# A change to a kernel

A Trainium2 kernel in Tile for eight cores. Each change is traced through the code before it is run; then its result is given, and at the end why.

## The inputs

From the reference program:

~~~python
D_MODEL = 1024
BATCH = 1
SEQ = 512
DEPTH = 2
N_A_LAYERS = DEPTH // 2
N_B_LAYERS = DEPTH - N_A_LAYERS
HEAD_DIM = 64
N_FOX_HEADS = 12
FOX_WIDTH = N_FOX_HEADS * HEAD_DIM
N_DIFF_HEADS = 6
DIFF_QK_WIDTH = N_DIFF_HEADS * 2 * HEAD_DIM
DIFF_V_WIDTH = N_DIFF_HEADS * 2 * HEAD_DIM
N_MEM = 256
N_MEM_HEADS = 4
MEM_WIDTH = N_MEM_HEADS * HEAD_DIM
MIX_WIDTH = FOX_WIDTH + MEM_WIDTH
A_IN_WIDTH = 3 * FOX_WIDTH + N_FOX_HEADS + MEM_WIDTH
B_IN_WIDTH = DIFF_QK_WIDTH + MEM_WIDTH
SHARED_KV_WIDTH = DIFF_QK_WIDTH + DIFF_V_WIDTH
D_FF = -(-8 * D_MODEL // (3 * 256)) * 256
BLOCK_Q = 128
ROPE_THETA = 10000.0
NORM_EPS = 1e-6
kernel_name = "yoco_fox_diffattn_hybrid"
_drawn_inputs = setup_float32
def setup_float32(seed: int = 0) -> dict:
    key = jax.random.key(0)
    ks = jax.random.split(key, 20)
    def nrm(k, shape, fan_in):
        return jax.random.normal(k, shape, jnp.float32) * (fan_in ** -0.5)
    def gain(k, shape):
        return 1.0 + 0.02 * jax.random.normal(k, shape, jnp.float32)
    return {
        "x": jax.random.normal(ks[0], (BATCH, SEQ, D_MODEL), jnp.float32),
        "mem": jax.random.normal(ks[1], (BATCH, N_MEM, D_MODEL), jnp.float32),
        "attn_norm_g": gain(ks[2], (DEPTH, D_MODEL)),
        "mem_norm_g": gain(ks[3], (DEPTH, D_MODEL)),
        "w_mem_kv": nrm(ks[4], (DEPTH, D_MODEL, 2 * MEM_WIDTH), D_MODEL),
        "w_out": nrm(ks[5], (DEPTH, MIX_WIDTH, D_MODEL), MIX_WIDTH),
        "ffn_norm_g": gain(ks[6], (DEPTH, D_MODEL)),
        "w_gate_up": nrm(ks[7], (DEPTH, D_MODEL, 2 * D_FF), D_MODEL),
        "w_down": nrm(ks[8], (DEPTH, D_FF, D_MODEL), D_FF),
        "a_w_in": nrm(ks[9], (N_A_LAYERS, D_MODEL, A_IN_WIDTH), D_MODEL),
        "a_b_f": jax.random.uniform(ks[10], (N_A_LAYERS, N_FOX_HEADS), jnp.float32, 1.0, 4.0),
        "b_w_in": nrm(ks[11], (N_B_LAYERS, D_MODEL, B_IN_WIDTH), D_MODEL),
        "b_lambda_q1": 0.1 * jax.random.normal(ks[12], (N_B_LAYERS, HEAD_DIM), jnp.float32),
        "b_lambda_k1": 0.1 * jax.random.normal(ks[13], (N_B_LAYERS, HEAD_DIM), jnp.float32),
        "b_lambda_q2": 0.1 * jax.random.normal(ks[14], (N_B_LAYERS, HEAD_DIM), jnp.float32),
        "b_lambda_k2": 0.1 * jax.random.normal(ks[15], (N_B_LAYERS, HEAD_DIM), jnp.float32),
        "b_subln_g": gain(ks[16], (N_B_LAYERS, 2 * HEAD_DIM)),
        "kv_norm_g": gain(ks[17], (D_MODEL,)),
        "w_kv_shared": nrm(ks[18], (D_MODEL, SHARED_KV_WIDTH), D_MODEL),
        "final_norm_g": gain(ks[19], (D_MODEL,)),
    }
def setup_float32(seed=0):
    import zlib
    import numpy as np
    out = dict(_drawn_inputs(seed))
    spreads = {}
    factors = {'attn_norm_g': 3.397,
     'mem_norm_g': 8.0,
     'b_lambda_q2': 200.0,
     'b_subln_g': 100.36,
     'kv_norm_g': 4.323,
     'final_norm_g': 22.816,
     'ffn_norm_g': 3.648,
     'b_lambda_q1': 2.736}
    for name, (base, spread) in spreads.items():
        noise = np.random.default_rng([zlib.crc32(name.encode()), seed]).standard_normal(out[name].shape)
        drawn = base * np.exp(spread * noise) if base else spread * noise
        out[name] = jnp.asarray(drawn.astype(out[name].dtype))
    for name, factor in factors.items():
        out[name] = (out[name] * factor).astype(out[name].dtype)
    return out
def setup_inputs():
    return {k: jnp.asarray(v).astype(jnp.bfloat16) for k, v in setup_float32(0).items()}
~~~

## The kernel

This version passes the check below. Parts that the changes do not touch are left out, as marked.

~~~python
import math
import numpy as np
import ml_dtypes
from concourse import mybir
import concourse.bass as bass
BF = mybir.dt.bfloat16
HF = mybir.dt.float16
F32 = mybir.dt.float32
ALU = mybir.AluOpType
ACT = mybir.ActivationFunctionType
AX = mybir.AxisListType
ds = bass.ds
# ... lines 13 to 15 left out
NEG = -1e30
def input_shard_spec():
    return {"x": (None, ("core_a", "core_b", "hbm"), None)}
def _consts():
    bf = ml_dtypes.bfloat16
    ident = np.eye(128, dtype=np.float32)
    perm = np.zeros((128, 128), np.float32)
    for i in range(128):
        perm[i ^ 32, i] = 1.0
    q = np.arange(128)
    tri = np.where(q[:, None] >= q[None, :], 0.0, NEG).astype(np.float32)
    uo = np.where(q[:, None] <= q[None, :], 1.0, 0.0).astype(np.float32)
    cb = np.concatenate([ident, perm, tri, uo], axis=1).astype(bf)
    msk = np.zeros((2, 128, 256), np.float32)
# ... lines 30 to 52 stand in the diff
    p_ = pid // 2
    own = p_ * 3 + e_ * 2
    sh = p_ * 3 + 1
    ET = mybir.EngineType
    from contextlib import ExitStack
    with ExitStack() as st:
        cp = st.enter_context(tc.sbuf_pool(name="cp", bufs=1))
        wk = st.enter_context(tc.sbuf_pool(name="wk", bufs=2))
        pp = st.enter_context(tc.psum_pool(name="pp", bufs=8))
        st.enter_context(tc.manual_schedule(engines={ET.PE, ET.SP, ET.Activation, ET.DVE, ET.Pool}))
        def ps(shape=(128, 512), dt=F32):
            return pp.tile(list(shape), dt, name="ps", tag="ps")
        def sb(shape, dt, name, **kw):
            return cp.tile(list(shape), dt, name=name, **kw)
        def load(dst, src, eng=None):
            return (eng or nc.sync).dma_start(out=dst, in_=src)
        def wcols(dst, w, off, n):
            return load(dst, w[:, ds(off, n)].rearrange("(k p) c -> p k c", p=128))
        def gate(dma, inst):
            tc.add_manual_dep(dma.ins, inst.ins.name, mybir.DependencyInfo(mybir.DependencyClass.Sync, mybir.DependencyReason.DATA),
                              reason="loads leave the DMA queues to the exchanges")
        x = ins["x"][0]
        wa = ins["a_w_in"][0]
        xo = sb([64, 1024], BF, "xo")
        load(xo[:], x[:, :])
        cb = sb([128, 512], BF, "cb")
        load(cb[:, 0:128], cb_d[:, 0:128])
        gr0 = sb([8, 128], BF, "gr0")
        load(gr0[:], ins["attn_norm_g"][0].rearrange("(a b) -> a b", b=128))
        S.preload_act_table_set("natural_log_exp_and_others")
        bfb = sb([128, 12], BF, "bfb")
        load(bfb[:], ins["a_b_f"][0:1, :].to_broadcast([128, 12]), nc.scalar)
        ident, perm, tri, upper = cb[:, 0:128], cb[:, 128:256], cb[:, 256:384], cb[:, 384:512]
        WV = sb([128, 8, 140], BF, "WVa")
        WK = sb([128, 8, 128], BF, "WKa")
# ... lines 88 to 96 stand in the diff
        V.memset(wz[:], 0.0)
        ones = sb([128, 128], BF, "ones")
# ... lines 99 to 113 stand in the diff
            for _ in range(n):
                T.matmul(o[:, 0:cols], wz[:, 0:128], wz[:, 0:cols], start=True, stop=True)
        def rstd_of(dst, ms):
            S.activation(dst, ms, ACT.Ln, bias=epst[0:dst.shape[0], :])
            return S.activation(dst, dst, ACT.Exp, scale=-0.5)
        AL = "R p S f -> S p R f"
        XT = [sb([128, 4, 2, 8, 64], HF, "XT0", tag="X0")]
        hT = sb([128, 2, 4, 8, 64], HF, "hT", tag="X1")
        RB = [sb([128, 8, 64], F32, f"RB{i}") for i in range(4)]
        RSt = [sb([128, 4, 8, 2, 64], HF, "RS0", tag="RS")]
        warm(3)
        ssx = sb([64, 2], F32, "ssx")
        jk = [wk.tile([64, 512], BF, name=f"jk{i}", tag="b512", bufs=6) for i in range(2)]
        S.activation(jk[0][:], xo[:, 0:512], ACT.Square, scale=1.0 / 32, accum_out=ssx[:, 0:1])
# ... lines 128 to 134 stand in the diff
        rstd_of(rx[:], rx[:])
        V.tensor_copy(g0[:], g0p[:])
        xh = sb([64, 1024], HF, "xh")
        V.tensor_scalar(xh[:], xo[:], rx[:], None, ALU.mult)
        pt = ps((128, 8, 64), HF)
        for k in range(8):
            T.transpose(pt[:, k, :], xh[:, k * 128:(k + 1) * 128], id16[0:64, 0:64])
        hs = sb([128, 2, 4, 64], HF, "hs")
        with tc.collective(replica_groups=G8, shared_outs=[hT[:]], sems=2) as cc:
            for h in range(2):
                hsi = V.tensor_tensor(hs[:, h], pt[:, 4 * h:4 * h + 4, :], g0[:, 4 * h:4 * h + 4].unsqueeze(2).to_broadcast([128, 4, 64]), ALU.mult)
                i0 = cc.remote_dma_broadcast_einops(hT[:, h], hs[:, h], remote_sem=cc.sems[h], repeat="R p k f -> S p k R f")
# ... lines 147 to 152 stand in the diff
        for i, n in enumerate(("attn_norm_g", "mem_norm_g", "ffn_norm_g")):
# ... lines 154 to 161 stand in the diff
        wcols(WV[:, :, 64:128], wa, sh * 64 + 1536, 64)
        WMK = [sb([128, 8, 128], BF, f"wmk{l}") for l in range(2)]
        WM = sb([128, 8, 64], BF, "WMa")
        def load_wmk(l):
            wcols(WMK[l][:, :, 0:64], ins["w_mem_kv"][l], p_ * 64, 64)
            wcols(WMK[l][:, :, 64:128], ins["w_mem_kv"][l], p_ * 64 + 256, 64)
        load_wmk(0)
        wcols(WM[:], wa, p_ * 64 + 2316, 64)
        load_wmk(1)
        WOa = sb([128, 8, 1024], BF, "WOa", tag="WO")
        wo = ins["w_out"][0]
        wo12 = wo[0:768, :].rearrange("(p m d) c -> m d p c", m=3, d=64)
        for h in range(2):
            load(WOa[0:64, 4 * h:4 * h + 4:2, :], wo12[0, :, 2 * h:2 * h + 2, :])
            load(WOa[0:64, 4 * h + 1:4 * h + 4:2, :], wo12[2, :, 2 * h:2 * h + 2, :])
            load(WOa[64:128, 2 * h:2 * h + 2, :], wo12[1, :, 2 * h:2 * h + 2, :])
            load(WOa[64:128, 4 + 2 * h:6 + 2 * h, :], wo[768 + 128 * h:896 + 128 * h, :].rearrange("(t p) c -> p t c", p=64))
        MJ = (128, 128, 96)
        GU = [sb([128, 8, 704], BF, f"GU{l}") for l in range(2)]
        WD = [sb([128, 3, 1024], BF, f"WD{l}") for l in range(2)]
        def load_gu(l, ks=(0, 4)):
            w = ins["w_gate_up"][l]
            return [load(GU[l][:, k:k + 4, 352 * h:352 * h + 352],
                         w[128 * k:128 * k + 512, ds(pid * 352 + 2816 * h, 352)].rearrange("(k p) c -> p k c", p=128))
                    for k in ks for h in range(2)]
        def load_wd(l):
            w = ins["w_down"][l]
            load(WD[l][:, 0:2, :], w[ds(pid * 352, 256), :].rearrange("(j p) c -> p j c", p=128))
            load(WD[l][0:96, 2, :], w[ds(pid * 352 + 256, 96), :])
        load_gu(0)
        wb, wkv = ins["b_w_in"][0], ins["w_kv_shared"]
        WKb = sb([128, 8, 128], BF, "WKb")
        WQb = sb([128, 8, 128], BF, "WQb")
        WMb = sb([128, 8, 64], BF, "WMb")
        WVb = sb([128, 8, 256], BF, "WVb")
        CR = sb([128, 512], F32, "CR")
        SR = sb([128, 512], F32, "SR")
        def load_b():
            first = wcols(WVb[:, :, 0:128], wkv, (own // 2) * 128 + 768, 128)
            wcols(WVb[:, :, 128:256], wkv, (sh // 2) * 128 + 768, 128)
            wcols(WKb[:, :, 0:64], wkv, own * 64, 64)
            wcols(WKb[:, :, 64:128], wkv, sh * 64, 64)
            wcols(WQb[:, :, 0:64], wb, own * 64, 64)
            wcols(WQb[:, :, 64:128], wb, sh * 64, 64)
            wcols(WMb[:], wb, p_ * 64 + 768, 64)
            return first
        sg = sb([128, 1], BF, "sg")
        lam4 = sb([128, 4, 64], BF, "lam4")
        def load_small():
# ... lines 211 to 213 left out
            for i, n in enumerate(("b_lambda_q1", "b_lambda_k1", "b_lambda_q2", "b_lambda_k2")):
                load(lam4[:, i, :], ins[n][0:1, :].to_broadcast([128, 64]))
        WOb = None
        def load_wob():
            wo1 = ins["w_out"][1]
            first = None
            for h in range(6):
                d = load(WOb[:, h, :], wo1[128 * h:128 * h + 128, :])
                first = first or d
            for h in range(2):
                load(WOb[64 * h:64 * h + 64, 6:8, :], wo1[768 + 128 * h:896 + 128 * h, :].rearrange("(t p) c -> p t c", p=64))
            return first
        def bcast_rows(rs, n):
            o = ps((n, 128 * len(rs)))
            for t, r in enumerate(rs):
                d = wk.tile([128, 128], F32, name="d32", bufs=2)
                V.tensor_scalar(d[:], ident, r[:], None, ALU.mult)
                T.matmul(o[:, 128 * t:128 * t + 128], ones32[:, 0:n], d[:], start=True, stop=True)
            return o
        MT = sb([128, 8, 256], BF, "MT")
        rm = []
        def tr8(src, idn, dt):
            pt = ps((128, 8, 128), dt)
            for k in range(8):
                T.transpose(pt[:, k, :], src[:, k * 128:(k + 1) * 128], idn)
            return pt
        def pre_mem_t(t):
            pt = tr8(mn[:, t, :], ident, BF)
            d = MT[:, :, 128 * t:128 * t + 128]
            junk = wk.tile([128, 1024], BF, name="junk", bufs=2)
            ss = wk.tile([128, 1], F32, name="ss", bufs=2)
            r_ = sb([128, 1], F32, f"rm{t}")
            if t:
                S.copy(d, pt[:])
                V.scalar_tensor_tensor(junk[:], mn[:, t, :], 1.0 / 1024, mn[:, t, :], ALU.mult, ALU.mult, accum_out=ss[:])
            else:
                V.tensor_copy(d, pt[:])
                S.activation(junk[:], mn[:, t, :], ACT.Square, scale=1.0 / 32, accum_out=ss[:])
            rstd_of(r_[:], ss[:])
# ... lines 253 to 259 stand in the diff
        kps, fps = ps((128, 8, 64)), ps((128, 4, 12))
        for h in range(2):
            for t in range(4):
                for k in range(4 * h, 4 * h + 4):
                    T.matmul(fps[:, t, :], hk(k)[:, 2 * t:2 * t + 2, :], WV[:, k, 128:140],
# ... lines 265 to 361 stand in the diff
            for i in range(n + 2):
                if i < n:
                    if tiles[i].pre:
                        tiles[i].pre()
                    st_max(tiles[i])
                if i + 1 < n:
                    st_scores(tiles[i + 1])
                if i < n:
                    st_exp(tiles[i])
                if 0 <= i - 1 < n:
                    st_av(tiles[i - 1], i)
        Tile_.pre = None
        YO = sb([64, 8, 64], HF, "YO")
        YS = sb([128, 8, 2, 32], HF, "YS")
        def evac_sh(dst):
            f = lambda ap: ap.rearrange("p (b i) -> p b i", i=32)
            return lambda y, s, eng: eng.tensor_tensor(dst, f(y), f(s), ALU.mult)
# ... lines 379 to 392 stand in the diff
            gps = ps((128, 64), BF)
            T.transpose(gps[:], gr[:], ident[0:64, 0:64])
            V.tensor_copy(gall[:], gps[:])
# ... lines 396 to 406 stand in the diff
            P.tensor_copy(wkh[:], w32[:])
            P.tensor_tensor(wkl[:], w32[:], wkh[:], ALU.subtract)
            fold(WMK[0], "m0", P, slice(64, 128))
            fold(WMK[1], "m1", P)
        def fold(w, g, eng=P, cols=slice(None)):
            g_ = gq if g == "q" else gall
            o = 0 if g == "q" else GI[g]
            h = w[:].bitcast(HF)
            n = w[:, 0, cols].shape[1]
            eng.tensor_tensor(h[:, :, cols], w[:, :, cols], g_[:, o:o + 8].unsqueeze(2).to_broadcast([128, 8, n]), ALU.mult)
            return h
# ... lines 418 to 447 stand in the diff
            kp = ps((64, 256))
            memk_mm(1, kp, [WMK[1][:].bitcast(HF)], range(8))
            memk_end(1, kp)
# ... lines 451 to 474 stand in the diff
        tl[5].pre = lambda: pre_memk0(1)
        attention(tl)
        Z = sb([128, 8, 64], HF, "Z")
        xoT = sb([128, 8, 64], BF, "xoT")
        def gather_piece(cc, sem, j, pcs, resid, xf, xb, XT_, ssp, goff, tag):
            xfj = xf[:, 2 * j:2 * j + 2, :]
            if goff is None:
                V.tensor_tensor(xb[:, j], pcs, resid, ALU.add)
            else:
                V.tensor_tensor(xfj, pcs, resid, ALU.add)
                V.tensor_tensor(xb[:, j], xfj, gall[:, goff + 2 * j:goff + 2 * j + 2].unsqueeze(2).to_broadcast([128, 2, 64]), ALU.mult)
            inc = cc.remote_dma_broadcast_einops(XT_[:, j], xb[:, j], remote_sem=sem, repeat="R p k f -> S p k R f")
            cc.wait_inc(sem, inc, acquire=[XT_[:, j]])
            if goff is None:
                V.tensor_tensor(xfj, pcs, resid, ALU.add)
            sq = wk.tile([128, 2, 64], BF, name="sq", bufs=4)
            S.activation(sq[:], xfj, ACT.Square)
            return sq
        def ss_piece(ssp, sq, j):
            for k in range(2):
                T.matmul(ssp[:], ones, sq[:, k, :], start=(j + k == 0), stop=(j == 3 and k == 1))
        last_r = [None]
        def rstd_send(cc, sem, ssp, RB_, name):
            ra = sb([128, 64], F32, name)
            last_r[0] = rstd_of(ra[:], ssp[:])
            inc = cc.remote_dma_broadcast_einops(RB_[:], ra[:], remote_sem=sem, repeat="R p f -> S p R f")
            cc.wait_inc(sem, inc, acquire=[RB_[:]])
        def residual_and_gather(cc, sems, name, wout, resid, XT_, RB_, goff):
            xf = sb([128, 8, 64], F32, f"{name}f", tag="xf", bufs=2)
            xb = sb([128, 4, 2, 64], HF, f"{name}b", tag="xb", bufs=2)
            ssp = ps((128, 64))
            sqs = []
            for j in range(4):
                o = wout(j)
                sqs.append(gather_piece(cc, sems[j], j, o[:], resid[:, 2 * j:2 * j + 2, :], xf, xb, XT_, ssp, goff, name))
# ... lines 510 to 514 left out
        def ffn(cc, sems, l, name, XT_, RB_, resid, XTn, RBn, goff, mid=None, fill=lambda j, h: None):
# ... lines 516 to 572 left out
            def reduce_piece(j):
# ... lines 574 to 578 left out
                sqs.append(gather_piece(cc, sems[4 + j], j, o[:], resid[:, 2 * j:2 * j + 2, :], xf, xb, XTn, ssp[0], goff, name))
# ... lines 580 to 616 left out
        with tc.collective(replica_groups=G8, shared_outs=[Z[:], XT[0][:], RB[0][:]], sems=7) as cc:
            i2 = cc.remote_dma_broadcast_einops(Z[0:64], YO[:], remote_sem=cc.sems[1], rearrange=AL)
            cc.wait_inc(cc.sems[1], i2, acquire=[Z[0:64]])
            i1 = cc.remote_dma_broadcast_einops(Z[64:128].rearrange("p (t r) f -> p t (r f)", t=2), YS[64:128], remote_sem=cc.sems[0],
# ... lines 621 to 635 left out
        bp = {}
        def proj_b(j, half):
            if not bp:
                bp["k"], bp["q"], bp["m"] = ps((128, 8, 64)), ps((128, 8, 64)), ps((64, 8, 32))
                bp["v"] = [ps((128, 2, 256)) for _ in range(2)]
            X = XT[1]
            for w, o in ((WKbh, bp["k"]), (WQbh, bp["q"])) if half == 0 else ():
                for k in (2 * j, 2 * j + 1):
                    T.matmul(o[:], w[:, k, :], X[:, j, k % 2], start=(k == 0), stop=(k == 7))
            if half == 0:
                return
            for k in (2 * j, 2 * j + 1):
                T.matmul(bp["m"][:], WMbh[:, k, :], X[:, j, k % 2, :, ds(e_ * 32, 32)], start=(k == 0), stop=(k == 7))
            for k in (2 * j, 2 * j + 1):
                for t in range(4):
                    T.matmul(bp["v"][t // 2][:, t % 2, :], X[:, j, k % 2, 2 * t:2 * t + 2, :], WVbh[:, k, :],
                             start=(k == 0 and t % 2 == 0), stop=(k == 7), skip_group_check=True)
        with tc.collective(replica_groups=G8, shared_outs=[XT[1][:], RB[1][:], RSt[0][:]], sems=9) as cc:
            x2f = ffn(cc, cc.sems, 0, "x2", XT[0], RB[0], x1f, XT[1], RB[1], None, mid=fold_v, fill=proj_b)
        R2 = RB[1]
        WOb = sb([128, 8, 1024], BF, "WOb", tag="WO")
# ... lines 657 to 661 left out
        P.tensor_tensor(lt[:], lv[:, :, 0, :], lv[:, :, 1, :], ALU.mult)
        ls = sb([128, 2], F32, "ls")
        V.tensor_reduce(ls[:], lt[:], AX.X, ALU.add)
        S.activation(ls[:], ls[:], ACT.Exp)
        nlam = sb([128, 1], F32, "nlam")
        V.tensor_tensor(nlam[:], ls[:, 1:2], ls[:, 0:1], ALU.subtract)
        V.tensor_scalar(nlam[:], nlam[:], -LAMBDA_INIT, None, ALU.add)
        sgf = sb([128, 1], F32, "sgf")
        V.tensor_scalar(sgf[:], sg[:], 1.0 - LAMBDA_INIT, None, ALU.mult)
        R2f = R2[:].rearrange("p r f -> p (r f)")
        def cols_of(R_, name):
            Rf = R_[:].rearrange("p r f -> p (r f)")
            rcp = ps((128, 4))
            for t in range(4):
                T.matmul(rcp[:, t:t + 1], Rf[0:1, 128 * t:128 * t + 128], one1[:], start=True, stop=True)
# ... lines 677 to 686 stand in the diff
            rf = raw[:].rearrange("p a b -> p (a b)")
            t1 = wk.tile([128, 512], HF, name="t1", tag="b512", bufs=6)
            V.tensor_tensor(t1[:], rf, CR[:], ALU.mult)
            t2 = wk.tile([128, 512], HF, name="t2", tag="b512", bufs=6)
            V.tensor_tensor(t2[:], rf, SR[:], ALU.mult)
            rot = ps()
# ... lines 693 to 702 stand in the diff
                S.activation(Vb[:, t, :], bp["v"][t // 2][:, t % 2, :], ACT.Copy, scale=RC[:, t:t + 1])
# ... lines 704 to 723 stand in the diff
        ZO = sb([128, 8, 64], HF, "ZO")
        ZS = sb([128, 4, 64], HF, "ZS")
        ZM = sb([64, 4, 64], HF, "ZM")
        with tc.collective(replica_groups=G8, shared_outs=[ZO[:], ZS[:], ZM[:], XT[2][:], RB[2][:]], sems=8) as cc:
            i0 = cc.remote_dma_broadcast_einops(ZM[:].rearrange("p r f -> p (r f)"), YMb[:], remote_sem=cc.sems[0], rearrange="R p S i -> S p (R i)")
            cc.wait_inc(cc.sems[0], i0, acquire=[ZM[:]])
            i1 = cc.remote_dma_broadcast_einops(ZS[:].rearrange("p r f -> p (r f)"), YSb[:], remote_sem=cc.sems[1], rearrange="R p S i -> S p (R i)")
            cc.wait_inc(cc.sems[1], i1, acquire=[ZS[:]])
            i2 = cc.remote_dma_broadcast_einops(ZO[:], YOb[:], remote_sem=cc.sems[2], rearrange=AL)
            cc.wait_inc(cc.sems[2], i2, acquire=[ZO[:]])
            ZM2 = sb([128, 2, 64], HF, "ZM2")
# ... lines 735 to 737 left out
            for j in range(4):
                o = ps((128, 2, 64))
                for mm in range(2):
                    m = 2 * j + mm
                    for t in range(2):
                        T.matmul(o[:, mm, :], WOb[:, 6 + t, 128 * m:128 * m + 128], ZM2[:, t, :], start=(mm + t == 0), stop=False, skip_group_check=True)
                wob.append(o)
            warm(4)
# ... lines 746 to 749 left out
            for u in range(2):
                V.scalar_tensor_tensor(ydv[:, u, 0, :], zs[:, u, 0, :], nlam[:], zo[:, u, 0, :], ALU.mult, ALU.add)
                V.scalar_tensor_tensor(ydv[:, u, 1, :], zo[:, u, 2, :], nlam[:], zo[:, u, 1, :], ALU.mult, ALU.add)
                V.scalar_tensor_tensor(ydv[:, u, 2, :], zo[:, u, 3, :], nlam[:], zs[:, u, 1, :], ALU.mult, ALU.add)
            YN = sb([128, 6, 64], HF, "YN")
            ysb = sb([128, 6, 64], BF, "ysb")
            yr = sb([128, 6, 64], F32, "yr")
            hv = [slice(0, 3), slice(3, 6)]
# ... lines 758 to 791 left out
~~~

## The check

Each version is built for the chip and then run in the instruction-level simulator with its race detector on. The run must end, and the outputs must be finite and agree with the reference within bounds. A version can fail by a data race, a semaphore race, a deadlock, NaN or inf, wrong values, a read of memory that it has not written, or a refusal by the build. The simulator fills memory that was never written with NaN and refuses most reads of bytes that still belong to an earlier tile. Tile gives a tile its slot at its first write; tiles of one tag take their slots in the order in which the code first writes them, while other ready work may be reordered; a deadlock over slots is found when the kernel is built.

## Change 1, to the kernel above

~~~diff
--- before.py
+++ after.py
@@ -30,23 +30,17 @@
     for e in range(2):
         rows = 64 * (q // 32) + 32 * e + (q % 32)
         msk[e] = np.where(rows[:, None] >= np.arange(256)[None, :], 0.0, NEG)
-    sel = np.zeros((8, 76, 256), np.float32)
-    for c in range(8):
-        p, e = c // 2, c % 2
-        for o in (0, 64):
-            sel[c, o + 3 * p + 2 * e, :128] = 1.0
-            sel[c, o + 3 * p + 1, 128:] = 1.0
     inv = np.power(10000.0, -np.arange(32, dtype=np.float64) * (2.0 / 64))
     ang = np.arange(512, dtype=np.float64)[None, :] * inv[np.arange(128) % 32][:, None]
     sgn = np.where((np.arange(128) % 64) < 32, -1.0, 1.0)[:, None]
     rope = np.concatenate([np.cos(ang), np.sin(ang) * -sgn], axis=1).astype(np.float32)
-    return cb, msk.astype(bf), sel.astype(bf), rope
+    return cb, msk.astype(bf), rope
 def kernel(tc, ins, outs):
     nc = tc.nc
     V, S, T, P = nc.vector, nc.scalar, nc.tensor, nc.gpsimd
     out = outs[0]
-    cb_d, msk_d, sel_d, rope_d = [
-        nc.inline_tensor(a, name=n) for a, n in zip(_consts(), ("cst_cb", "cst_msk", "cst_sel", "cst_rope"))
+    cb_d, msk_d, rope_d = [
+        nc.inline_tensor(a, name=n) for a, n in zip(_consts(), ("cst_cb", "cst_msk", "cst_rope"))
     ]
     pid = nc.partition_id()
     e_ = pid % 2
@@ -88,9 +82,9 @@
         WQ = sb([128, 8, 128], BF, "WQa")
         load(WV[:, :, 128:140], wa[:, 2304:2316].rearrange("(k p) c -> p k c", p=128))
         mn = sb([128, 2, 1024], BF, "mn")
-        load(mn[:], ins["mem"][0].rearrange("(t p) c -> p t c", p=128))
         wcols(WK[:, :, 0:64], wa, own * 64 + 768, 64)
         wcols(WK[:, :, 64:128], wa, sh * 64 + 768, 64)
+        load(mn[:, 0, :], ins["mem"][0, 0:128, :])
         epst = sb([128, 1], F32, "epst")
         V.memset(epst[:], EPS)
         wz = sb([128, 512], BF, "wz")
@@ -99,15 +93,32 @@
         V.memset(ones[:], 1.0 / 1024)
         one512 = sb([128, 384], BF, "one512")
         P.memset(one512[:], 1.0)
-        ones32 = sb([128, 64], F32, "ones32")
+        ones32 = sb([128, 128], F32, "ones32")
         P.memset(ones32[:], 1.0)
         one1 = sb([1, 1], F32, "one1")
         P.memset(one1[:], 1.0)
-        crow = sb([76, 512], HF, "crow")
-        P.memset(crow[:], 0.0)
         id16 = sb([128, 128], HF, "id16")
         ones16 = sb([128, 128], HF, "ones16")
         P.memset(ones16[:], 1.0)
+        lo_row = sb([128, 1], F32, "lo_row")
+        P.tensor_tensor(lo_row[:], ident[:, 1:2], ident[:, 65:66], ALU.add)
+        def ext(n, name, hi, one=None, c=None):
+            t = sb([128, n], HF, name)
+            o = 0 if hi else 64
+            P.memset(t[o:o + 64, :], 0.0)
+            if c is not None:
+                P.memset(t[o:o + 2, :], c)
+            if one is not None:
+                P.memset(t[o + 32:o + 33, :], one)
+            return t
+        nlx = sb([128, 4, 2, 64], HF, "nlx")
+        nly = sb([128, 4, 2, 64], HF, "nly")
+        P.memset(nlx[:], 0.0)
+        P.memset(nly[:], 0.0)
+        KXo, KXs = ext(512, "KXo", False, 1.0), ext(512, "KXs", True, 1.0)
+        QXo, QXs = ext(512, "QXo", False, c=-1.0), ext(256, "QXs", True, c=-1.0)
+        VaX = sb([128, 4, 4, 64], HF, "VaX")
+        P.memset(VaX[:], 1.0)
         P.tensor_copy(id16[:], ident)
         def warm(n, cols=512):
             o = ps()
@@ -128,7 +139,6 @@
         V.scalar_tensor_tensor(jk[1][:], xo[:, 512:1024], 1.0 / 1024, xo[:, 512:1024], ALU.mult, ALU.mult, accum_out=ssx[:, 1:2])
         g0p = ps((128, 8), BF)
         T.transpose(g0p[:], gr0[:], ident[0:8, 0:8])
-        warm(4)
         g0 = sb([128, 8], F32, "g0")
         rx = sb([64, 1], F32, "rx")
         V.tensor_tensor(rx[:], ssx[:, 0:1], ssx[:, 1:2], ALU.add)
@@ -147,6 +157,7 @@
                 cc.wait_inc(cc.sems[h], i0, acquire=[hT[:, h]])
         gate(wcols(WQ[:, :, 0:64], wa, own * 64, 64), hsi)
         wcols(WQ[:, :, 64:128], wa, sh * 64, 64)
+        load(mn[:, 1, :], ins["mem"][0, 128:256, :])
         load(cb[:, 128:512], cb_d[:, 128:512])
         gr = sb([64, 128], BF, "gr")
         GI = dict(a0=0, a1=8, m0=16, m1=24, f0=32, f1=40, kv=48, fin=56)
@@ -154,8 +165,6 @@
             load(gr[16 * i:16 * i + 16, :], ins[n][:, :].rearrange("l (a b) -> (l a) b", b=128))
         for i, n in enumerate(("kv_norm_g", "final_norm_g")):
             load(gr[48 + 8 * i:56 + 8 * i, :], ins[n][:].rearrange("(a b) -> a b", b=128))
-        sel = sb([76, 256], BF, "sel")
-        load(sel[:], sel_d[ds(pid, 1), :, :].rearrange("a p c -> p (a c)"))
         msk = sb([128, 256], BF, "msk")
         load(msk[:], msk_d[ds(e_, 1), :, :].rearrange("a p c -> p (a c)"))
         wcols(WV[:, :, 0:64], wa, own * 64 + 1536, 64)
@@ -253,7 +262,6 @@
             rm.append(r_)
         warm(1)
         pre_mem_t(0)
-        pre_mem_t(1)
         warm(4)
         def hk(k):
             return hT[:, k // 4, k % 4]
@@ -265,97 +273,105 @@
                              start=(k == 0 and t == 0), stop=(k == 7), skip_group_check=True)
             for k in range(4 * h, 4 * h + 4):
                 T.matmul(kps[:], WK[:, k, :], hk(k), start=(k == 0), stop=(k == 7))
-        zf = sb([128, 4, 12], F32, "zf")
-        V.tensor_tensor(zf[:], fps[:], bfb[:].unsqueeze(1).to_broadcast([128, 4, 12]), ALU.add)
-        az = sb([128, 48], F32, "az")
-        zff = zf[:].rearrange("p a b -> p (a b)")
-        S.activation(az[:], zff, ACT.Abs)
+        zf = sb([128, 4, 2, 2], F32, "zf")
+        for g, hd in enumerate((sh, own)):
+            V.tensor_tensor(zf[:, :, g, :], fps[:, :, ds(hd, 1)].to_broadcast([128, 4, 2]),
+                            bfb[:, ds(hd, 1)].unsqueeze(1).to_broadcast([128, 4, 2]), ALU.add)
+        az = sb([128, 4, 2, 2], F32, "az")
+        S.activation(az[:], zf[:], ACT.Abs)
         S.activation(az[:], az[:], ACT.Exp, scale=-1.0)
         S.activation(az[:], az[:], ACT.Ln, bias=1.0)
-        zm = sb([128, 48], F32, "zm")
-        V.tensor_scalar(zm[:], zff, -1.0, 0.0, ALU.mult, ALU.max)
-        KTa = sb([128, 512], HF, "KTa")
-        S.copy(KTa[:], kps[:].rearrange("p a b -> p (a b)"))
-        nlf = sb([128, 48], F32, "nlf")
+        zm = sb([128, 4, 2, 2], F32, "zm")
+        V.tensor_scalar(zm[:], zf[:], -1.0, 0.0, ALU.mult, ALU.max)
+        S.copy(KXo[0:64, :], kps[0:64].rearrange("p a b -> p (a b)"))
+        V.tensor_copy(KXs[64:128, :], kps[64:128].rearrange("p a b -> p (a b)"))
+        nlf = sb([128, 4, 2, 2], F32, "nlf")
         V.tensor_tensor(nlf[:], zm[:], az[:], ALU.add)
-        nlh = sb([128, 4, 12], HF, "nlh")
-        nhf = nlh[:].rearrange("p a b -> p (a b)")
-        V.tensor_copy(nhf, nlf[:])
-        nll = sb([128, 4, 12], HF, "nll")
-        V.tensor_tensor(nll[:].rearrange("p a b -> p (a b)"), nlf[:], nhf, ALU.subtract)
-        ncs = ps((12, 512))
-        for b in range(4):
-            for i, w in enumerate((nlh, nll)):
-                T.matmul(ncs[:, 128 * b:128 * b + 128], w[:, b, :], upper, start=(b == 0 and i == 0), stop=(b == 3 and i == 1), skip_group_check=True)
-                if b < 3:
-                    T.matmul(ncs[:, 128 * b + 128:512], w[:, b, :], one512[:, 0:384 - 128 * b], start=False, stop=False, skip_group_check=True)
+        V.tensor_copy(nlx[:, :, :, 0:2], nlf[:])
+        V.tensor_tensor(nly[:, :, :, 0:2], nlf[:], nlx[:, :, :, 0:2], ALU.subtract)
         def proj(w, n, rhs_of, N=512, shape=None):
             o = ps((n, N) if shape is None else shape)
             for k in range(8):
-                T.matmul(o[:], w[:, k, 0:n], rhs_of(k), start=(k == 0), stop=(k == 7))
+                T.matmul(o[:], w(k), rhs_of(k), start=(k == 0), stop=(k == 7))
             return o
-        qps = proj(WQ, 128, hk, shape=(128, 8, 64))
-        S.copy(crow[0:12, :], ncs[:])
-        V.tensor_tensor(crow[64:76, :], ncs[:], crow[0:12, :], ALU.subtract)
-        QOa = sb([64, 512], HF, "QOa")
-        V.tensor_scalar(QOa[:], qps[0:64].rearrange("p a b -> p (a b)"), 0.125, None, ALU.mult)
-        QSa = sb([128, 8, 32], HF, "QSa")
-        V.tensor_scalar(QSa[64:128], qps[64:128, :, ds(e_ * 32, 32)], 0.125, None, ALU.mult)
-        Va = sb([128, 4, 128], HF, "Va")
+        qps = proj(lambda k: WQ[:, k, :], 128, hk, shape=(128, 8, 64))
+        ncs = ps()
+        for b in range(4):
+            for i, w in enumerate((nlx, nly)):
+                l = w[:, b].rearrange("p a b -> p (a b)")
+                T.matmul(ncs[:, 128 * b:128 * b + 128], l, upper, start=(b == 0 and i == 0), stop=(b == 3 and i == 1), skip_group_check=True)
+                if b < 3:
+                    T.matmul(ncs[:, 128 * b + 128:512], l, one512[:, 0:384 - 128 * b], start=False, stop=False, skip_group_check=True)
+        S.activation(QXo[0:64, :], qps[0:64].rearrange("p a b -> p (a b)"), ACT.Copy, scale=0.125)
+        V.tensor_scalar(QXs[64:128].rearrange("p (b i) -> p b i", i=32), qps[64:128, :, ds(e_ * 32, 32)], 0.125, None, ALU.mult)
+        hx = sb([128, 512], HF, "hx")
+        S.copy(hx[:], ncs[:])
+        V.scalar_tensor_tensor(KXo[64:66, :], hx[64:66, :], lo_row[64:66, :], ncs[64:66, :], ALU.mult, ALU.subtract)
+        def pre_sh():
+            V.scalar_tensor_tensor(KXs[0:2, :], hx[0:2, :], lo_row[0:2, :], ncs[0:2, :], ALU.mult, ALU.subtract)
         def v_tile(t):
-            v = ps((128, 128))
+            v = ps((128, 2, 64))
             for k in range(8):
                 T.matmul(v[:], hk(k)[:, 2 * t:2 * t + 2, :], WV[:, k, 0:128], start=(k == 0), stop=(k == 7))
-            S.copy(Va[:, t, :], v[:])
+            S.copy(VaX[:, t, 0:4:3, :], v[:])
         def sub32(ap):
             return ap.rearrange("p (b s) -> p b s", s=64)[:, :, ds(e_ * 32, 32)]
         class Tile_:
             pass
-        def mk_tile(q, kT, nk, biases, vof, dv, part0, evac):
+        def mk_tile(pairs, cols, nk, masks, vof, dv, mrow, evac):
             a = Tile_()
-            a.q, a.kT, a.nk, a.biases, a.vof, a.dv, a.p0, a.evac = q, kT, nk, biases, vof, dv, part0, evac
+            a.pairs = [(q[:, cols], k[:, 0:nk]) for q, k in pairs]
+            a.mdst = pairs[-1][0][mrow:mrow + 1, cols]
+            a.nk, a.masks, a.vof, a.dv, a.mrow, a.evac = nk, masks, vof, dv, mrow, evac
             return a
         def st_scores(a):
             nk = a.nk
             a.s = s = ps()
-            T.matmul(s[:, 0:nk], a.q, a.kT, start=True, stop=not a.biases)
-            for i, (l, r, c0) in enumerate(a.biases):
-                T.matmul(s[:, c0:nk], l, r, start=False, stop=(i == len(a.biases) - 1))
-            a.t = t = ps()
-            for b in range(nk // 128):
-                o = t[:, 128 * b:128 * b + 128]
-                T.matmul(o, a.kT[:, 128 * b:128 * b + 128], a.q, start=(b == 0), stop=False, skip_group_check=True)
-                for l, r, c0 in a.biases:
+            mm = [(q, k, 0) for q, k in a.pairs] + a.masks
+            for i, (l, r, c0) in enumerate(mm):
+                T.matmul(s[:, c0:nk], l, r, start=(i == 0), stop=(i == len(mm) - 1))
+            a.t = ps()
+            a.started = False
+            st_t(a, [(q, k, 0) for q, k in a.pairs[:-1]] + a.masks, False)
+        def st_t(a, mm, last):
+            nb = a.nk // 128
+            for b in range(nb):
+                for l, r, c0 in mm:
                     c = 128 * b - c0
                     if c >= 0:
-                        T.matmul(o, r[:, c:c + 128], l, start=False, stop=False, skip_group_check=True)
+                        T.matmul(a.t[:, 128 * b:128 * b + 128], r[:, c:c + 128], l, start=not a.started,
+                                 stop=last and b == nb - 1, skip_group_check=True)
+                        a.started = True
         def st_max(a):
-            a.nm = wk.tile([128, 1], F32, name="nm", bufs=6)
-            V.tensor_reduce(a.nm[:], a.s[:, 0:a.nk], AX.X, ALU.max, negate=True)
-            a.dg = wk.tile([128, 128], HF, name="dg", bufs=4)
-            V.tensor_scalar(a.dg[:], id16[:], a.nm[:], None, ALU.mult)
+            nm = wk.tile([128, 1], HF, name="nm", bufs=6)
+            V.tensor_reduce(nm[:], a.s[:, 0:a.nk], AX.X, ALU.max, negate=True)
+            mt = ps((128, 128))[a.mrow:a.mrow + 1, :]
+            T.matmul(mt, nm[:], id16[:], start=True, stop=True)
+            V.tensor_copy(a.mdst, mt)
         def st_exp(a):
-            nk = a.nk
-            T.matmul(a.t[:, 0:nk], ones16[:], a.dg[:].unsqueeze(1).to_broadcast([128, nk // 128, 128]), start=False, stop=True,
-                     skip_group_check=True)
+            st_t(a, [(a.pairs[-1][0], a.pairs[-1][1], 0)], True)
             a.pT = wk.tile([128, 512], HF, name="pT", bufs=3)
-            S.activation(a.pT[:, 0:nk], a.t[:, 0:nk], ACT.Exp)
+            S.activation(a.pT[:, 0:a.nk], a.t[:, 0:a.nk], ACT.Exp)
         def st_av(a, i):
             nb = a.nk // 128
-            y = ps((128, 2, 128))
-            yv = y[a.p0:a.p0 + a.dv]
-            for h in range(2):
+            if a.dv == 64:
+                y = ps((128, 128))
                 for b in range(nb):
-                    T.matmul(yv[:, h, :], ones16[:, 0:a.dv] if h else a.vof(b), a.pT[:, 128 * b:128 * b + 128],
-                             start=(b + h == 0), stop=(b == nb - 1), skip_group_check=True)
-            sm = wk.tile([128, 128], F32, name="sm", bufs=3)[a.p0:a.p0 + a.dv]
-            V.reciprocal(sm, yv[:, 1, :])
-            if i % 2:
-                ys = wk.tile([128, 128], F32, name="ys", bufs=3)[a.p0:a.p0 + a.dv]
-                S.copy(ys, yv[:, 0, :])
-                a.evac(ys, sm, P)
+                    T.matmul(y[:], a.vof(b), a.pT[:, 128 * b:128 * b + 128], start=(b == 0), stop=(b == nb - 1))
+                lo = a.mrow == 96
+                yv, sv = (y[0:64], y[64:128]) if lo else (y[64:128], y[0:64])
+                dst = slice(0, 64) if lo else slice(64, 128)
             else:
-                a.evac(yv[:, 0, :], sm, V)
+                y = ps((128, 2, 128))
+                for h in range(2):
+                    for b in range(nb):
+                        T.matmul(y[:, h, :], ones16[:] if h else a.vof(b), a.pT[:, 128 * b:128 * b + 128],
+                                 start=(b + h == 0), stop=(b == nb - 1), skip_group_check=True)
+                yv, sv, dst = y[:, 0, :], y[:, 1, :], slice(0, 128)
+            sm = wk.tile([128, 128], F32, name="sm", bufs=3)[dst]
+            S.activation(sm, sv, ACT.Ln)
+            S.activation(sm, sm, ACT.Exp, scale=-1.0)
+            a.evac(yv, sm, V)
         def attention(tiles):
             n = len(tiles)
             st_scores(tiles[0])
@@ -379,14 +395,16 @@
         def evac_own(Y, t):
             f = lambda ap: ap.rearrange("p (s f) -> p s f", f=64)
             return lambda y, s, eng: eng.tensor_tensor(Y[:, 2 * t:2 * t + 2, :], f(y), f(s), ALU.mult)
-        MQh = sb([64, 256], HF, "MQh")
-        MQl = sb([64, 256], HF, "MQl")
-        mkh = [sb([64, 256], HF, f"mk{l}") for l in range(2)]
-        mkl0 = sb([64, 256], HF, "mkl0")
-        mv = [sb([128, 2, 64], HF, f"mv{l}") for l in range(2)]
+        MQ2, MK2 = sb([128, 256], HF, "MQ2"), sb([128, 256], HF, "MK2")
+        MQx, MKx = ext(256, "MQx", True), ext(256, "MKx", True, 1.0)
+        MK1, MQ1 = ext(256, "MK1", False, 1.0), ext(256, "MQ1", False)
+        mvX = sb([128, 2, 4, 64], HF, "mvX")
+        P.memset(mvX[:], 1.0)
+        KBo, KBs = ext(512, "KBo", False, 1.0), ext(512, "KBs", True, 1.0)
+        QBo, QBs = ext(512, "QBo", False), ext(256, "QBs", True)
         gall = sb([128, 64], F32, "gall")
         gq = sb([128, 8], F32, "gq")
-        Rm = sb([64, 256], F32, "Rm")
+        Rm = sb([128, 256], F32, "Rm")
         wkh = sb([128, 8, 64], HF, "wkh")
         wkl = sb([128, 8, 64], HF, "wkl")
         def pre_gains():
@@ -396,11 +414,14 @@
             V.tensor_scalar(gq[:], gall[:, 8:16], 0.125, None, ALU.mult)
         def gain_b(o, n):
             return gall[:, o:o + 8].unsqueeze(2).to_broadcast([128, 8, n])
+        def dup(w):
+            return w.unsqueeze(1).to_broadcast([128, 2, 64])
         def pre_mq():
-            mps = proj(WM, 64, lambda k: hk(k)[:, :, ds(e_ * 32, 32)], shape=(64, 8, 32))
+            mps = proj(lambda k: dup(WM[:, k, :]), 128, lambda k: hk(k)[:, :, ds(e_ * 32, 32)], shape=(128, 8, 32))
             mf = mps[:].rearrange("p a b -> p (a b)")
-            S.activation(MQh[:], mf, ACT.Copy, scale=0.125)
-            V.scalar_tensor_tensor(MQl[:], mf, 0.125, MQh[:], ALU.mult, ALU.subtract)
+            S.activation(MQ2[:], mf, ACT.Copy, scale=0.125)
+            V.tensor_copy(MQx[64:128, :], MQ2[64:128, :])
+            V.scalar_tensor_tensor(MQ2[0:64], mf[0:64], 0.125, MQ2[0:64], ALU.mult, ALU.subtract)
         def pre_wk():
             w32 = sb([128, 8, 64], F32, "wk32")
             P.tensor_tensor(w32[:], WMK[0][:, :, 0:64], gain_b(GI["m0"], 64), ALU.mult)
@@ -418,30 +439,30 @@
         def memk_mm(l, kp, ws, ks):
             for k in ks:
                 for i, w in enumerate(ws):
-                    T.matmul(kp[:], w[:, k, 0:64], MT[:, k, :], start=(k + i == 0), stop=(k == 7 and i == len(ws) - 1))
+                    T.matmul(kp[:], dup(w[:, k, 0:64]) if kp.shape[0] == 128 else w[:, k, 0:64], MT[:, k, :], start=(k + i == 0), stop=(k == 7 and i == len(ws) - 1))
         def memk_end(l, kp):
             wh = WMK[l][:].bitcast(HF)
             if l == 0:
-                k32 = sb([64, 256], F32, "mk32")
+                k32 = sb([128, 256], F32, "mk32")
                 V.tensor_tensor(k32[:], kp[:], Rm[:], ALU.mult)
-                S.copy(mkh[0][:], k32[:])
-                V.tensor_tensor(mkl0[:], k32[:], mkh[0][:], ALU.subtract)
+                S.copy(MK2[:], k32[:])
+                V.tensor_tensor(MKx[64:128], k32[64:128], MK2[64:128], ALU.subtract)
             else:
-                V.tensor_tensor(mkh[1][:], kp[:], Rm[:], ALU.mult)
+                V.tensor_tensor(MK1[0:64], kp[:], Rm[0:64], ALU.mult)
             vp = ps((128, 2, 64))
             for t in range(2):
                 for k in range(8):
                     T.matmul(vp[:, t, :], MT[:, k, 128 * t:128 * t + 128], wh[:, k, 64:128], start=(k == 0), stop=(k == 7))
             for t in range(2):
-                S.activation(mv[l][:, t, :], vp[:, t, :], ACT.Copy, scale=rm[t][:])
+                S.activation(mvX[:, t, 3 * (1 - l), :], vp[:, t, :], ACT.Copy, scale=rm[t][:])
         memk = {}
         def pre_memk0(stage):
             if stage == 0:
-                memk["p"] = ps((64, 256))
+                memk["p"] = ps((128, 256))
             if stage < 2:
                 memk_mm(0, memk["p"], [wkh, wkl], range(4 * stage, 4 * stage + 4))
             if stage == 1:
-                Rp = bcast_rows(rm, 64)
+                Rp = bcast_rows(rm, 128)
                 V.tensor_copy(Rm[:], Rp[:])
                 memk_end(0, memk["p"])
         def memk1():
@@ -451,24 +472,22 @@
         tl = []
         for t in (3, 2, 1, 0):
             nk = 128 * (t + 1)
-            tl.append(mk_tile(QOa[:, 128 * t:128 * t + 128], KTa[0:64, 0:nk], nk,
-                              [(sel[:, 0:128], crow[:, 0:nk], 0), (ident, tri, nk - 128)],
-                              lambda b: Va[:, b, 0:64], 64, 0, evac_own(YO, t)))
-        qs = QSa[64:128].rearrange("p b i -> p (b i)")
+            tl.append(mk_tile([(QXo, KXo)], slice(128 * t, 128 * t + 128), nk, [(ident, tri, nk - 128)],
+                              lambda b: VaX[:, b, 0:2, :], 64, 96, evac_own(YO, t)))
         for t in (1, 0):
             nk = 256 * (t + 1)
-            tl.append(mk_tile(qs[:, 128 * t:128 * t + 128], KTa[64:128, 0:nk], nk,
-                              [(sel[:, 128:256], crow[:, 0:nk], 0), (ident, msk[:], nk - 256)],
-                              lambda b: Va[:, b, 64:128], 64, 64, evac_sh(YS[64:128, 4 * t:4 * t + 4, 0, :])))
+            tl.append(mk_tile([(QXs, KXs)], slice(128 * t, 128 * t + 128), nk, [(ident, msk[:], nk - 256)],
+                              lambda b: VaX[:, b, 2:4, :], 64, 32, evac_sh(YS[64:128, 4 * t:4 * t + 4, 0, :])))
         for t in range(2):
-            qsl = slice(128 * t, 128 * t + 128)
-            tl.append(mk_tile(MQh[:, qsl], mkh[0][:], 256, [(MQl[:, qsl], mkh[0][:], 0), (MQh[:, qsl], mkl0[:], 0)],
-                              lambda b: mv[0][:, b, :], 64, 64, evac_sh(YS[64:128, 4 * t:4 * t + 4, 1, :])))
+            tl.append(mk_tile([(MQ2, MK2), (MQx, MKx)], slice(128 * t, 128 * t + 128), 256, [],
+                              lambda b: mvX[:, b, 2:4, :], 64, 32, evac_sh(YS[64:128, 4 * t:4 * t + 4, 1, :])))
         pre_gains()
         pre_wk()
         def pre_v():
             for t in range(4):
                 v_tile(t)
+            pre_sh()
+            pre_mem_t(1)
         tl[1].pre = pre_v
         tl[3].pre = pre_mq
         tl[4].pre = lambda: pre_memk0(0)
@@ -677,10 +696,6 @@
             RC = sb([128, 4], F32, name)
             V.tensor_copy(RC[:], rcp[:])
             return RC
-        KTb = sb([128, 512], HF, "KTb")
-        QOb = sb([64, 512], HF, "QOb")
-        QSb = sb([128, 8, 32], HF, "QSb")
-        MQb = sb([64, 8, 32], HF, "MQb")
         Vb = sb([128, 4, 256], HF, "Vb")
         rots = []
         for raw in (bp["k"], bp["q"]):
@@ -693,10 +708,12 @@
             T.matmul(rot[:], id16[:], t1[:], start=True, stop=False)
             T.matmul(rot[:], perm, t2[:], start=False, stop=True)
             rots.append(rot)
-        V.tensor_tensor(MQb[:], bp["m"][:], R2[0:64, :, ds(e_ * 32, 32)], ALU.mult)
-        V.tensor_tensor(KTb[:], rots[0][:], R2f, ALU.mult)
-        V.tensor_tensor(QSb[64:128], sub32(rots[1][64:128, :]), R2[64:128, :, ds(e_ * 32, 32)], ALU.mult)
-        V.tensor_tensor(QOb[:], rots[1][0:64, :], R2f[0:64], ALU.mult)
+        V.tensor_tensor(MQ1[0:64].rearrange("p (b i) -> p b i", i=32), bp["m"][:], R2[0:64, :, ds(e_ * 32, 32)], ALU.mult)
+        V.tensor_tensor(KBs[64:128], rots[0][64:128, :], R2f[64:128], ALU.mult)
+        V.tensor_tensor(QBs[64:128].rearrange("p (b i) -> p b i", i=32), sub32(rots[1][64:128, :]), R2[64:128, :, ds(e_ * 32, 32)], ALU.mult)
+        def own_ops():
+            V.tensor_tensor(KBo[0:64], rots[0][0:64, :], R2f[0:64], ALU.mult)
+            V.tensor_tensor(QBo[0:64], rots[1][0:64, :], R2f[0:64], ALU.mult)
         def v_scale():
             RC = cols_of(R2, "RC")
             for t in range(4):
@@ -704,20 +721,19 @@
         YOb = sb([128, 8, 64], HF, "YOb")
         YSb = sb([128, 8, 32], HF, "YSb")
         YMb = sb([64, 8, 32], HF, "YMb")
-        mqb = MQb[:].rearrange("p b i -> p (b i)")
         tl = []
         for t in range(2):
-            tl.append(mk_tile(mqb[:, 128 * t:128 * t + 128], mkh[1][:], 256, [], lambda b: mv[1][:, b, :], 64, 0,
-                              evac_sh(YMb[:, 4 * t:4 * t + 4, :])))
-        qs = QSb[64:128].rearrange("p b i -> p (b i)")
+            tl.append(mk_tile([(MQ1, MK1)], slice(128 * t, 128 * t + 128), 256, [],
+                              lambda b: mvX[:, b, 0:2, :], 64, 96, evac_sh(YMb[:, 4 * t:4 * t + 4, :])))
         for t in (1, 0):
             nk = 256 * (t + 1)
-            tl.append(mk_tile(qs[:, 128 * t:128 * t + 128], KTb[64:128, 0:nk], nk, [(ident, msk[:], nk - 256)],
-                              lambda b: Vb[:, b, 128:256], 128, 0, evac_sh(YSb[:, 4 * t:4 * t + 4, :])))
+            tl.append(mk_tile([(QBs, KBs)], slice(128 * t, 128 * t + 128), nk, [(ident, msk[:], nk - 256)],
+                              lambda b: Vb[:, b, 128:256], 128, 32, evac_sh(YSb[:, 4 * t:4 * t + 4, :])))
         for t in (3, 2, 1, 0):
             nk = 128 * (t + 1)
-            tl.append(mk_tile(QOb[:, 128 * t:128 * t + 128], KTb[0:64, 0:nk], nk, [(ident, tri, nk - 128)],
-                              lambda b: Vb[:, b, 0:128], 128, 0, evac_own(YOb, t)))
+            tl.append(mk_tile([(QBo, KBo)], slice(128 * t, 128 * t + 128), nk, [(ident, tri, nk - 128)],
+                              lambda b: Vb[:, b, 0:128], 128, 96, evac_own(YOb, t)))
+        tl[3].pre = own_ops
         tl[2].pre = v_scale
         attention(tl)
         XT.append(sb([128, 4, 2, 8, 64], HF, "XT2", tag="X0"))
~~~

### Trace

1. Diff inventory, in order.
- `_consts` and inline tensors: `sel` dropped, three constants remain.
- `mn` load split: half 0 early, half 1 after the gated `WQ` load.
- Setup: `ones32` widened to 128 columns, `crow` dropped; `lo_row`, `ext`, `nlx`, `nly`, `KXo/KXs/QXo/QXs`, `VaX` added.
- One `warm(4)` and the early `pre_mem_t(1)` dropped; the latter moves into `pre_v`.
- Forget-gate chain: own and shared head only; `ncs` becomes [128,512]; `proj` takes a callable.
- `mk_tile`, `st_scores`, `st_t`, `st_max`, `st_exp`, `st_av` rewritten.
- Memory operands `MQ2/MK2/MQx/MKx/MK1/MQ1/mvX`, B operands `KBo/KBs/QBo/QBs`, `Rm` at 128 rows, `dup` stationaries.
- Tile lists for both layers; `own_ops` delays two reads of `rots`.

2. Gate chain. `own` = 3p+2e is at most 11 and `sh` at most 10, so `ds(hd, 1)` stays inside 12 columns of `fps` and `bfb`. In `nlx[:, b]`, flattened to 128 columns, columns 0,1 hold the shared head and 64,65 the own head; the rest are zero from `P.memset(nlx[:], 0.0)`. So `ncs` rows 0,1 are shared and 64,65 own. Its first matmul has start=True on b=0, i=0; the write into columns 128:512 has start=False. The Trainium skill's PSUM page says a start clears the bits of the whole bank, so those columns overwrite. Every later b accumulates. Sound.

3. Are the bias rows right? `lo_row` is ident column 1 plus column 65: one at rows 1 and 65. `KXo[64]` = hx·0 − ncs = −hi; `KXo[65]` = hx − ncs = −lo. `QXo[64:66]` is −1, so the product is +ncs, as `sel`·`crow` gave. `KXs[0:2]` likewise, in `pre_sh`, called from `tl[1].pre`; its first reader is `st_scores(tiles[4])` at i=3. Closed.

4. Uninitialised extension rows? `ext(512, "KXo", False, 1.0)` has o=64: rows 64:128 zero, row 96 one. `QXo` rows 64:128 zero, 64:66 −1, row 96 zero. Rows 0:64 come from `kps` and `qps`. For hi, o=0: rows 0:64 are covered, row 32 is the one, and rows 64:128 are data. `MQx` data come from `MQ2[64:128]`, `MKx` data from `k32` minus `MK2`. `MK1[0:64]` and `MQ1[0:64]` are written by `memk_end(1)` and the R2 multiply. All 128 rows of each pair have a writer. The repeated Pool memsets touch each partition from its own core only, and Tile orders the other engines.

5. Does the score pass see a stale max? `mdst` is row 96 or 32 of the query at this tile's columns, zero when `s` is formed. `st_max` writes −max there after the reduce, which follows `s`. Columns are disjoint between tiles of one operand. `st_exp` then multiplies the last pair, with K's row of ones, adding −max to each key. In fp16 the max near 400 errs by 0.125; the same value enters numerator and sum, and the old `dg` was fp16 as well. No overflow.

6. The `a.t` bank. Own tile t=3, nk=512: mask c0=384, so at scores only block 3 is written, start=True. At `st_exp` blocks 0..2 find bits clear and overwrite; block 3 adds. Tile t=0: one block. Shared nk=512, c0=256: block 2 starts, block 3 follows with start=False on clear bits. Memory A: pairs[:-1] writes blocks 0 and 1, then the last pair adds. Memory B: nothing at scores, and `st_exp` starts on block 0. Mask transpose: `r[:, c:c+128]` against ident gives tri[q,k]. Right.

7. `st_max` legality. `nm` is [128,1] HF, `id16` moving, output one row at partition 96 or 32. The tensor engine page allows output starts 0/32/64/96 as column tiles. The reduce is a max, with no sum taken in fp16. Whether the builder objects to an fp16 output there, the Trainium skill does not say. The copy reads PSUM row 96 and writes SBUF row 96.

8. `st_av`. Own: `VaX[:, b, 0:2]` is [v, ones]; `v_tile` writes slots 0 and 3 by `0:4:3`, from v columns 0:64 and 64:128. Rows 0:64 are y and 64:128 the sum. Shared: slots 2:4, [ones, v]. mrow 96 selects `lo`, and output partitions match `YO` (0:64) and `YS[64:128]`. `mvX` slot 3·(1−l): l=0 gives 3, l=1 gives 0, matching 2:4 and 0:2. The sum is about one or more, so Ln is finite and Exp(−ln) its reciprocal; both share the preloaded table set. dv=128: h=1 follows on clear bits. ScalarE reads rows 64:128 and writes 0:64 with equal counts. Good.

9. Memory operands. `dup` gives a zero-step [128,2,64] stationary, 128 columns, inside the step range on the tensor page. MQ2 is lo over hi, taken after `MQx` copied hi; dot `MK2` = (lo+hi)·khi; MQx·MKx = hi·klo. These are the same three products. `Rm` has 128 rows because `ones32` has 128 columns. `rm[1]` and `MT`'s second half come at `tl[1].pre`, before `tl[4].pre` and `tl[5].pre`.

10. Slots: is there a deadlock over eight banks? Layer B holds two `v` banks and two `rots` into the loop. At i=1: 4 + s2, t2, y0 = 7; s1, mt1 and t1 are released by already issued reduce, copy and exp. At i=2 `rcp` makes 4 + s2, t2, rcp = 7; then `v` frees. At i=3 `own_ops` frees `rots`, before `st_scores(tiles[4])` reads `KBo`. Layer A: `ncs` lives to i=1 with s1, t1, a `v` and `pt`: below eight. At `tl[5].pre`: p, s5, t5, Rp, vp. No circular wait.

11. Conflicts: `kps` is read by ScalarE rows 0:64 and VectorE 64:128; `ncs` by ScalarE then VectorE. Tile serialises same-bank pairs of two engines within a tile. VectorE two-SBUF inputs, such as `k32[64:128]` with `MK2[64:128]`, share a quadrant. Space grows by about 10 KiB, far from the limit on the printed tiles.

12. Forecast: no fault is found. The riskiest new access is the one-row write of −max into `QXo[96]` between two matmul readings; `V.tensor_copy(a.mdst, mt)`, tracked by Tile, orders it. Remaining risk is a builder rule on the fp16 reduce output or the zero-step stationary. A pass is expected.

Verdict before the run: it passes the check (chance of passing: 77 in 100).

### Result

The version was refused by the build.

~~~text
AssertionError: matmul: the stationary operand (lhsT) lowers to [[512, 128], [0, 2], [1, 64]], which must be a [K, M] pattern with exactly one free dimension (got 3 dims including the partition dim); slice or rearrange lhsT so its free dims merge (the compiler back end: "RHS AP can only have one free dimension")
~~~

## Trying a fix

The message refuses a stationary operand with two free dimensions, `[0, 2]` and `[1, 64]`; a zero step cannot merge with a unit step. The added `dup` builds that pattern. The first caller in program order is `pre_mq`, at `tl[3].pre`, and the `WM` row of 8 x 64 elements gives the step of 512. `memk_mm` would repeat the slip for layer 0 with `wkh` and `wkl`, whose rows are also 512 elements. One repair is to supply 128 contiguous columns holding the 64 weights twice. Storing both copies in `WM`, `wkh` and `wkl` keeps one 128-row product and one accumulation group per bank; two half-height products would interleave two groups across the stages of `pre_memk0`. The `VaX` and `mvX` slices are contiguous, so they merge.

~~~diff
--- before.py
+++ after.py
@@ -171,10 +171,11 @@
         wcols(WV[:, :, 64:128], wa, sh * 64 + 1536, 64)
         WMK = [sb([128, 8, 128], BF, f"wmk{l}") for l in range(2)]
-        WM = sb([128, 8, 64], BF, "WMa")
+        WM = sb([128, 8, 128], BF, "WMa")
         def load_wmk(l):
             wcols(WMK[l][:, :, 0:64], ins["w_mem_kv"][l], p_ * 64, 64)
             wcols(WMK[l][:, :, 64:128], ins["w_mem_kv"][l], p_ * 64 + 256, 64)
         load_wmk(0)
-        wcols(WM[:], wa, p_ * 64 + 2316, 64)
+        wcols(WM[:, :, 0:64], wa, p_ * 64 + 2316, 64)
+        wcols(WM[:, :, 64:128], wa, p_ * 64 + 2316, 64)
         load_wmk(1)
         WOa = sb([128, 8, 1024], BF, "WOa", tag="WO")
@@ -406,6 +407,6 @@
         gq = sb([128, 8], F32, "gq")
         Rm = sb([128, 256], F32, "Rm")
-        wkh = sb([128, 8, 64], HF, "wkh")
-        wkl = sb([128, 8, 64], HF, "wkl")
+        wkh = sb([128, 8, 128], HF, "wkh")
+        wkl = sb([128, 8, 128], HF, "wkl")
         def pre_gains():
             gps = ps((128, 64), BF)
@@ -415,8 +416,6 @@
         def gain_b(o, n):
             return gall[:, o:o + 8].unsqueeze(2).to_broadcast([128, 8, n])
-        def dup(w):
-            return w.unsqueeze(1).to_broadcast([128, 2, 64])
         def pre_mq():
-            mps = proj(lambda k: dup(WM[:, k, :]), 128, lambda k: hk(k)[:, :, ds(e_ * 32, 32)], shape=(128, 8, 32))
+            mps = proj(lambda k: WM[:, k, :], 128, lambda k: hk(k)[:, :, ds(e_ * 32, 32)], shape=(128, 8, 32))
             mf = mps[:].rearrange("p a b -> p (a b)")
             S.activation(MQ2[:], mf, ACT.Copy, scale=0.125)
@@ -426,6 +425,7 @@
             w32 = sb([128, 8, 64], F32, "wk32")
             P.tensor_tensor(w32[:], WMK[0][:, :, 0:64], gain_b(GI["m0"], 64), ALU.mult)
-            P.tensor_copy(wkh[:], w32[:])
-            P.tensor_tensor(wkl[:], w32[:], wkh[:], ALU.subtract)
+            for c in (slice(0, 64), slice(64, 128)):
+                P.tensor_copy(wkh[:, :, c], w32[:])
+                P.tensor_tensor(wkl[:, :, c], w32[:], wkh[:, :, c], ALU.subtract)
             fold(WMK[0], "m0", P, slice(64, 128))
             fold(WMK[1], "m1", P)
@@ -440,5 +440,5 @@
             for k in ks:
                 for i, w in enumerate(ws):
-                    T.matmul(kp[:], dup(w[:, k, 0:64]) if kp.shape[0] == 128 else w[:, k, 0:64], MT[:, k, :], start=(k + i == 0), stop=(k == 7 and i == len(ws) - 1))
+                    T.matmul(kp[:], w[:, k, 0:64 if l else 128], MT[:, k, :], start=(k + i == 0), stop=(k == 7 and i == len(ws) - 1))
         def memk_end(l, kp):
             wh = WMK[l][:].bitcast(HF)
~~~

All three duplicated stationaries become one run of 128 columns, while layer 1 keeps its 64. Each of `WM`, `wkh` and `wkl` grows by 1 KiB per partition, 3 KiB in all; the printed tiles leave room, though left-out ones are uncounted. The Pool copies write disjoint column halves of the same partitions. The first refusal stopped the build before slot allocation and simulation, so a PSUM deadlock or a numerical fault may still show. Chance of passing: 77 in 100.

The patched version was refused by the build.

~~~text
ValueError: Not enough space for pool "wk" with 27.75 kb per partition, max_allocated=0 in MemoryType.SB. There was 26.90625 kb per partition left
Pool allocated at kernel.py:54
~~~

### A second try, on top of the first

The run shows the first cause held and its patch fell short on space: the stationary is no longer refused, and the pools are now sized. Pool `wk` asks for 27.75 KiB per partition and finds 26.90625 left, a lack of 0.84375. The first patch widened `WM`, `wkh` and `wkl` by 1 KiB each, so before it 29.90625 KiB was left, and those 3 KiB caused the lack. A repair has to make up at least 0.84375 KiB; this one returns it from `cp` without giving up the contiguous copies. `wk32` holds 8 x 64 x 4 = 2048 bytes and is read only inside `pre_wk`; `Vb` holds 4 x 256 x 2 = 2048 and is first written by `v_scale` in layer B. One tag for both lets these disjoint lifetimes share a slot.

~~~diff
--- before.py
+++ after.py
@@ -423,5 +423,5 @@
             V.scalar_tensor_tensor(MQ2[0:64], mf[0:64], 0.125, MQ2[0:64], ALU.mult, ALU.subtract)
         def pre_wk():
-            w32 = sb([128, 8, 64], F32, "wk32")
+            w32 = sb([128, 8, 64], F32, "wk32", tag="w32")
             P.tensor_tensor(w32[:], WMK[0][:, :, 0:64], gain_b(GI["m0"], 64), ALU.mult)
             for c in (slice(0, 64), slice(64, 128)):
@@ -697,5 +697,5 @@
             V.tensor_copy(RC[:], rcp[:])
             return RC
-        Vb = sb([128, 4, 256], HF, "Vb")
+        Vb = sb([128, 4, 256], HF, "Vb", tag="w32")
         rots = []
         for raw in (bp["k"], bp["q"]):
~~~

The shared slot returns 2 KiB: 28.90625 KiB is left against 27.75 wanted, a margin of 1.15625. The first write of `Vb` waits only for the Pool reads in `pre_wk`, which depend on nothing in layer B, so the tag adds no cycle; `WOa` and `WOb` share a slot the same way. Slots in PSUM, races and values of the rewritten attention are still unproved by any run. Chance of passing: 77 in 100.

The patched version passed the check.

The check passes with three contiguous stationaries and one shared slot, and the patch cures both faults; it was not run on a chip. It gives up a little: a second `WM` load, two more Pool instructions, and 1 KiB net. The 1.15625 KiB margin is arithmetic. The forecast's "waits only for the Pool reads in `pre_wk`" holds for the slot alone; `Vb` also waits for `bp["v"]` and `RC`.

## Why change 1 failed

The build takes as lhsT only a pattern with exactly one free dimension, as its message states. Before the change `proj` passed `w[:, k, 0:n]` and `memk_mm` passed `w[:, k, 0:64]`, each one contiguous run. The second rule, which refused only the first try's version, is of space: all SBUF pools share one partition's bytes, and in `cp` each tag with `bufs=1` reserves its largest tile for the whole kernel, even a tile dead after `pre_wk`.

On a chip. The build refuses this version, so no program exists and nothing reaches a chip.

The trace in hindsight. Step 9 went wrong. It reached the exact operand, "a zero-step [128,2,64] stationary, 128 columns", and closed it with "inside the step range on the tensor page". That range is the Fast Weight Load condition on the column step, a speed mode; it says nothing about how many free dimensions lhsT may have. Step 12 named "the zero-step stationary" as a leftover risk but still forecast a pass.

Other stationary operands with several dimensions could merge: `nlx[:, b].rearrange("p a b -> p (a b)")` is flattened explicitly, and `hk(k)[:, 2 * t:2 * t + 2, :]` is contiguous.

Step 11's "Space grows by about 10 KiB" is a miscount: by the printed diff `cp` grows by about 4.6 KiB and `wk` loses 2.5 KiB with `dg` and `ys`, so the net growth is about 2 KiB. Its "far from the limit on the printed tiles" was not safe either. By the first try's message, 29.90625 KiB would have been left without its 3 KiB, against 27.75 wanted: a margin of 2.15625 KiB. Tiles in left-out lines count too, so the printed ones could not settle it, and the first try's "the printed tiles leave room" failed on the same ground.

Step 8's "Ln is finite" for a sum of about one or more stands. Step 4 gives a false reason that no run tests: the Q7 cores are counted from the operand's start partition, so in `ext` the memset of 64 rows gives row `o + 32` to the third core and the memset of that row alone gives it to the first. The memsets therefore do not touch each partition from one core only. The patched version leaves those lines as they were.

To carry over. When a change puts a broadcast or strided view in the lhsT place of a matmul, write its [step, count] list and check that the free dimensions merge into one; a step range given for a weight-load speed mode does not settle that. When the cure is a stored copy, count its bytes against the space left, and look for a dead tile whose slot can be shared.
